# Reordering of work across engines in the mLSTM head loop, the windowed attention units and the Strassen-style gate/up units

A Trainium2 kernel in raw Bass, reviewed for correctness before it was run.

## The reference

~~~python
import jax, jax.numpy as jnp
from jax import lax
import numpy as np
D_MODEL = 2048
BATCH = 1
SEQ = 512
DEPTH = 1
MIX_WIDTH = D_MODEL
MLSTM_WIDTH = MIX_WIDTH // 2
ATTN_WIDTH = MIX_WIDTH - MLSTM_WIDTH
MLSTM_HEADS = 4
MLSTM_HEAD_DIM = MLSTM_WIDTH // MLSTM_HEADS
MLSTM_CHUNK = 128
CONV_WIDTH = 5
ATTN_HEAD_DIM = 128
ATTN_HEADS = ATTN_WIDTH // ATTN_HEAD_DIM
ATTN_KV_HEADS = 2
ATTN_KV_WIDTH = ATTN_KV_HEADS * ATTN_HEAD_DIM
WINDOW = 128
ATTN_BLOCK = 128
ROPE_THETA = 10000.0
D_FF = -(-(8 * D_MODEL) // (3 * 256)) * 256
N_GATES = 4 * MLSTM_HEADS
IN_PROJ = 4 * MLSTM_WIDTH + N_GATES + ATTN_WIDTH + 2 * ATTN_KV_WIDTH
EPS = 1e-6
NEG_INF = -1e30
kernel_name = 'hymba_mlstm_swa_adaln_block'
def rmsnorm(x, g):
    xf = x.astype(jnp.float32)
    y = xf * lax.rsqrt(jnp.mean(xf * xf, axis=-1, keepdims=True) + EPS)
    return (y * g.astype(jnp.float32)).astype(x.dtype)
def head_layernorm(h):
    mu = jnp.mean(h, axis=-1, keepdims=True)
    hc = h - mu
    return hc * lax.rsqrt(jnp.mean(hc * hc, axis=-1, keepdims=True) + EPS)
def rope(t, positions):
    d = t.shape[-1]
    half = d // 2
    inv = ROPE_THETA ** (-jnp.arange(half, dtype=jnp.float32) * 2.0 / d)
    ang = positions.astype(jnp.float32)[..., None] * inv
    cos = jnp.cos(ang)[:, :, None, :]
    sin = jnp.sin(ang)[:, :, None, :]
    tf = t.astype(jnp.float32)
    t1, t2 = tf[..., :half], tf[..., half:]
    return jnp.concatenate([t1 * cos - t2 * sin, t2 * cos + t1 * sin], axis=-1).astype(t.dtype)
def centred_depthwise_conv(u, w, b):
    C = u.shape[-1]
    pad = CONV_WIDTH // 2
    y = lax.conv_general_dilated(u, w.astype(u.dtype)[:, None, :], window_strides=(1,),
                                 padding=[(pad, pad)], dimension_numbers=('NWC', 'WIO', 'NWC'),
                                 feature_group_count=C)
    return y + b.astype(u.dtype)
def mlstm_chunkwise(q, k, v, log_i, log_f):
    B, H, S, d = q.shape
    L = MLSTM_CHUNK
    nc = S // L
    def to_chunks(t):
        return jnp.moveaxis(t.reshape(t.shape[:2] + (nc, L) + t.shape[3:]), 2, 0)
    xs = (to_chunks(q), to_chunks(k), to_chunks(v), to_chunks(log_i), to_chunks(log_f))
    tri = jnp.tril(jnp.ones((L, L), dtype=bool))
    def step(carry, inp):
        C, n, m = carry
        qj, kj, vj, li, lf = inp
        b = jnp.cumsum(lf, axis=-1)
        dmat = jnp.where(tri, b[..., :, None] - b[..., None, :] + li[..., None, :], NEG_INF)
        inter = b + m[..., None]
        m_t = jnp.maximum(inter, jnp.max(dmat, axis=-1))
        w = jnp.exp(dmat - m_t[..., None])
        a = jnp.exp(inter - m_t)
        qk = jnp.einsum('bhtd,bhsd->bhts', qj, kj) * w
        num = a[..., None] * jnp.einsum('bhtd,bhde->bhte', qj, C) + jnp.einsum('bhts,bhse->bhte', qk, vj)
        den = a * jnp.einsum('bhtd,bhd->bht', qj, n) + jnp.sum(qk, axis=-1)
        h = num / jnp.maximum(jnp.abs(den), jnp.exp(-m_t))[..., None]
        bl = b[..., -1]
        g = bl[..., None] - b + li
        m_new = jnp.maximum(bl + m, jnp.max(g, axis=-1))
        sc = jnp.exp(bl + m - m_new)
        wk = jnp.exp(g - m_new[..., None])[..., None] * kj
        C_new = sc[..., None, None] * C + jnp.einsum('bhsd,bhse->bhde', wk, vj)
        n_new = sc[..., None] * n + jnp.sum(wk, axis=-2)
        return (C_new, n_new, m_new), h
    init = (jnp.zeros((B, H, d, d), jnp.float32), jnp.zeros((B, H, d), jnp.float32),
            jnp.zeros((B, H), jnp.float32))
    _, hs = lax.scan(step, init, xs)
    return jnp.moveaxis(hs, 0, 2).reshape(B, H, S, d)
def windowed_gqa(q, k, v, sink):
    B, S, H, d = q.shape
    G = k.shape[2]
    R = H // G
    blk = ATTN_BLOCK
    nb = S // blk
    qb = q.reshape(B, nb, blk, G, R, d)
    pad = ((0, 0), (blk, blk), (0, 0), (0, 0))
    kp = jnp.pad(k, pad).reshape(B, nb + 2, blk, G, d)
    vp = jnp.pad(v, pad).reshape(B, nb + 2, blk, G, d)
    kb = jnp.concatenate([kp[:, :-2], kp[:, 1:-1], kp[:, 2:]], axis=2)
    vb = jnp.concatenate([vp[:, :-2], vp[:, 1:-1], vp[:, 2:]], axis=2)
    s = jnp.einsum('bnqgrd,bnkgd->bngrqk', qb, kb).astype(jnp.float32) * (d ** -0.5)
    qpos = jnp.arange(nb)[:, None] * blk + jnp.arange(blk)[None, :]
    kpos = (jnp.arange(nb)[:, None] - 1) * blk + jnp.arange(3 * blk)[None, :]
    rel = kpos[:, None, :] - qpos[:, :, None]
    valid = (jnp.abs(rel) <= WINDOW) & (kpos[:, None, :] >= 0) & (kpos[:, None, :] < S)
    s = jnp.where(valid[None, :, None, None, :, :], s, NEG_INF)
    sink_l = jnp.broadcast_to(sink.astype(jnp.float32).reshape(G, R)[None, None, :, :, None, None],
                              s.shape[:-1] + (1,))
    p = jax.nn.softmax(jnp.concatenate([s, sink_l], axis=-1), axis=-1)[..., :-1]
    o = jnp.einsum('bngrqk,bnkgd->bnqgrd', p.astype(v.dtype), vb)
    return o.reshape(B, S, H, d)
def hybrid_mixer(h, positions, w_in, b_gates, w_conv, b_conv, g_mlstm_out, sink, g_attn_out, w_out):
    B, S, _ = h.shape
    f32 = jnp.float32
    proj = h @ w_in.astype(h.dtype)
    sizes = [MLSTM_WIDTH, MLSTM_WIDTH, MLSTM_WIDTH, MLSTM_WIDTH, N_GATES, ATTN_WIDTH, ATTN_KV_WIDTH]
    cuts = [int(v) for v in np.cumsum(sizes)]
    mq, mk, mv, mo, gpre, aq, ak, av = jnp.split(proj, cuts, axis=-1)
    qk = jax.nn.silu(centred_depthwise_conv(jnp.concatenate([mq, mk], axis=-1), w_conv, b_conv))
    mq, mk = jnp.split(qk, 2, axis=-1)
    def heads(t):
        return t.reshape(B, S, MLSTM_HEADS, MLSTM_HEAD_DIM).transpose(0, 2, 1, 3).astype(f32)
    q = heads(mq)
    k = heads(mk) * (MLSTM_HEAD_DIM ** -0.5)
    v = heads(mv)
    gates = (gpre.astype(f32) + b_gates.astype(f32)).reshape(B, S, 4, MLSTM_HEADS).transpose(2, 0, 3, 1)
    li_f, lf_f = gates[0], jax.nn.log_sigmoid(gates[1])
    li_b, lf_b = gates[2], jax.nn.log_sigmoid(gates[3])
    h_fwd = mlstm_chunkwise(q, k, v, li_f, lf_f)
    flip = lambda t: jnp.flip(t, axis=2)
    h_bwd = flip(mlstm_chunkwise(flip(q), flip(k), flip(v), flip(li_b), flip(lf_b)))
    hm = head_layernorm(h_fwd + h_bwd).transpose(0, 2, 1, 3).reshape(B, S, MLSTM_WIDTH)
    m_out = (jax.nn.sigmoid(mo.astype(f32)) * hm * g_mlstm_out.astype(f32)).astype(h.dtype)
    aq = rope(aq.reshape(B, S, ATTN_HEADS, ATTN_HEAD_DIM), positions)
    ak = rope(ak.reshape(B, S, ATTN_KV_HEADS, ATTN_HEAD_DIM), positions)
    av = av.reshape(B, S, ATTN_KV_HEADS, ATTN_HEAD_DIM)
    a_out = windowed_gqa(aq, ak, av, sink).reshape(B, S, ATTN_WIDTH)
    a_out = rmsnorm(a_out, g_attn_out)
    return jnp.concatenate([m_out, a_out], axis=-1) @ w_out.astype(h.dtype)
def swiglu(h, w_gate, w_up, w_down):
    return (jax.nn.silu(h @ w_gate.astype(h.dtype)) * (h @ w_up.astype(h.dtype))) @ w_down.astype(h.dtype)
def setup_inputs(seed: int = 0) -> dict:
    key = jax.random.key(seed)
    ks = jax.random.split(key, 20)
    f32 = jnp.float32
    s_d = D_MODEL ** -0.5
    x = jax.random.normal(ks[0], (BATCH, SEQ, D_MODEL), f32)
    c = jax.random.normal(ks[1], (BATCH, D_MODEL), f32)
    positions = (jnp.arange(SEQ, dtype=jnp.int32)[None, :]
                 + jax.random.randint(ks[2], (BATCH, 1), 0, 4096, dtype=jnp.int32))
    w_ada = jax.random.normal(ks[3], (DEPTH, D_MODEL, 6 * D_MODEL), f32) * s_d
    b_ada = 0.02 * jax.random.normal(ks[4], (DEPTH, 6 * D_MODEL), f32)
    g_norm1 = 1.0 + 0.02 * jax.random.normal(ks[5], (DEPTH, D_MODEL), f32)
    g_norm2 = 1.0 + 0.02 * jax.random.normal(ks[6], (DEPTH, D_MODEL), f32)
    w_in = jax.random.normal(ks[7], (DEPTH, D_MODEL, IN_PROJ), f32) * s_d
    f_bias = jnp.linspace(3.0, 6.0, MLSTM_HEADS, dtype=f32)
    zero_b = jnp.zeros((MLSTM_HEADS,), f32)
    base = jnp.concatenate([zero_b, f_bias, zero_b, f_bias])
    b_gates = base[None, :] + 0.1 * jax.random.normal(ks[8], (DEPTH, N_GATES), f32)
    w_conv = jax.random.normal(ks[9], (DEPTH, CONV_WIDTH, 2 * MLSTM_WIDTH), f32) * (CONV_WIDTH ** -0.5)
    b_conv = 0.02 * jax.random.normal(ks[10], (DEPTH, 2 * MLSTM_WIDTH), f32)
    g_mlstm_out = 1.0 + 0.02 * jax.random.normal(ks[11], (DEPTH, MLSTM_WIDTH), f32)
    sink = 0.5 * jax.random.normal(ks[12], (DEPTH, ATTN_HEADS), f32)
    g_attn_out = 1.0 + 0.02 * jax.random.normal(ks[13], (DEPTH, ATTN_WIDTH), f32)
    w_out = jax.random.normal(ks[14], (DEPTH, MIX_WIDTH, D_MODEL), f32) * (MIX_WIDTH ** -0.5)
    w_gate = jax.random.normal(ks[15], (DEPTH, D_MODEL, D_FF), f32) * s_d
    w_up = jax.random.normal(ks[16], (DEPTH, D_MODEL, D_FF), f32) * s_d
    w_down = jax.random.normal(ks[17], (DEPTH, D_FF, D_MODEL), f32) * (D_FF ** -0.5)
    g_final = 1.0 + 0.02 * jax.random.normal(ks[18], (D_MODEL,), f32)
    return {'x': x, 'c': c, 'positions': positions, 'w_ada': w_ada, 'b_ada': b_ada,
            'g_norm1': g_norm1, 'g_norm2': g_norm2, 'w_in': w_in, 'b_gates': b_gates,
            'w_conv': w_conv, 'b_conv': b_conv, 'g_mlstm_out': g_mlstm_out, 'sink': sink,
            'g_attn_out': g_attn_out, 'w_out': w_out, 'w_gate': w_gate, 'w_up': w_up,
            'w_down': w_down, 'g_final': g_final}
def reference(x, c, positions, w_ada, b_ada, g_norm1, g_norm2, w_in, b_gates, w_conv, b_conv,
              g_mlstm_out, sink, g_attn_out, w_out, w_gate, w_up, w_down, g_final):
    for l in range(DEPTH):
        mod = jax.nn.silu(c) @ w_ada[l].astype(c.dtype) + b_ada[l].astype(c.dtype)
        sh1, sc1, gt1, sh2, sc2, gt2 = [t[:, None, :] for t in jnp.split(mod, 6, axis=-1)]
        h = rmsnorm(x, g_norm1[l]) * (1.0 + sc1) + sh1
        x = x + gt1 * hybrid_mixer(h, positions, w_in[l], b_gates[l], w_conv[l], b_conv[l],
                                   g_mlstm_out[l], sink[l], g_attn_out[l], w_out[l])
        h = rmsnorm(x, g_norm2[l]) * (1.0 + sc2) + sh2
        x = x + gt2 * swiglu(h, w_gate[l], w_up[l], w_down[l])
    return rmsnorm(x, g_final)
_drawn_inputs = setup_inputs
def setup_inputs(seed=0):
    import zlib
    import numpy as np
    out = dict(_drawn_inputs(seed))
    spreads = {}
    factors = {'g_norm1': 8.0,
     'g_norm2': 4.296,
     'b_conv': 8.0,
     'g_mlstm_out': 8.0,
     'sink': 8.0,
     'g_attn_out': 6.919,
     'g_final': 2.819}
    for name, (base, spread) in spreads.items():
        noise = np.random.default_rng([zlib.crc32(name.encode()), seed]).standard_normal(out[name].shape)
        drawn = base * np.exp(spread * noise) if base else spread * noise
        out[name] = __import__('jax').numpy.asarray(drawn.astype(out[name].dtype))
    for name, factor in factors.items():
        out[name] = (out[name] * factor).astype(out[name].dtype)
    return out
~~~

## The kernel before

This version passed the check below.

Parts that the change does not touch are left out, as marked.

~~~python
from contextlib import ExitStack
import numpy as np
import concourse.bass as bass
from concourse import mybir
F32 = mybir.dt.float32
F32R = mybir.dt.float32r
I32 = mybir.dt.int32
ALU = mybir.AluOpType
ACT = mybir.ActivationFunctionType
AX = mybir.AxisListType
P = 128
D = 2048
S = 512
KT = D // P
TB = S // P
HEADS = 4
HD = 256
CONV = 5
AH = 8
AD = 128
GATES = 16
FF = 5632
CH = 512
NCH = FF // CH
SLOT = 2048
EPS = 1e-6
NEG = -1e30
MAGIC = 1.5 * 2.0 ** 23
TWO_PI = 2.0 * np.pi
# ... lines 30 to 32 left out
PI_SAFE = 3.1415925
COL_AK = 4 * 1024 + GATES + 1024
COL_AV = COL_AK + 256
COL_G = 4 * 1024
COL_AQ = COL_G + GATES
C_G1, C_G2, C_GF, C_BC, C_GM, C_GA, C_C, C_BA, C_WC, C_END = 0, 16, 32, 48, 64, 72, 80, 96, 192, 272
PAIRS = [(i, j) for i in range(TB) for j in range(i + 1)]
PAIR = {p: n for n, p in enumerate(PAIRS)}
GR = 36
class Chain:
    def __init__(self, eng, sem):
        self.eng, self.sem, self.base, self.n = eng, sem, 0, 0
    def link(self, ins):
        ins.then_inc(self.sem, 1)
        self.n += 1
        self.eng.wait_ge(self.sem, self.base + self.n)
    def enter(self, iteration, first, each):
        self.start, self.each = self.base + self.n, each
        self.base, self.n = iteration * each + (self.start - first * each), 0
# ... lines 52 to 54 left out
def program(nc, x, c, positions, w_ada, b_ada, g1, g2, w_in, b_gates, w_conv, b_conv, gm, sink, ga,
            w_out, w_gate, w_up, w_down, gf, rope_inv, out, x1_keep, aT_keep):
    ctx = ExitStack()
    with ctx:
# ... lines 59 to 112 left out
        HT, HK = S // 2, KT // 2
# ... lines 114 to 144 left out
        SK_AT = [mix + 32768, mix + 40960, mix + 49152, big + 49152, big + 57344, mix, mix + 16384, mix + 8192]
# ... lines 146 to 157 left out
        RAW = [[nraw[0][:, 0:2 * S], nraw[0][:, 2 * S:4 * S], acc[:, 0:2 * S]],
               [nraw[1][:, 0:2 * S], nraw[1][:, 2 * S:4 * S], acc[:, 2 * S:4 * S]]]
        T2K = [araw[j // 2][:, (j % 2) * 2 * S:(j % 2 + 1) * 2 * S] for j in range(4)]
        EHI = [nhi[e // 2][:, (e % 2) * 2 * S:(e % 2 + 1) * 2 * S] for e in range(4)]
        ELO = [nlo[e // 2][:, (e % 2) * 2 * S:(e % 2 + 1) * 2 * S] for e in range(4)]
# ... lines 163 to 169 left out
        ps = [ctx.enter_context(nc.psum_tensor(f"ps{i}", [P, S], F32)) for i in range(8)]
        def sem(name):
            return ctx.enter_context(nc.semaphore(name))
# ... lines 173 to 208 left out
        usum_ok, uhi_ok, ulo_ok, u_used = map(sem, ["usum_ok", "uhi_ok", "ulo_ok", "u_used"])
        x1_ok, mid_ok, end_ok, mg_ok, vg_ok, a1_ok, a0_ok, tr_ps, tr_sb = map(
            sem, ["x1_ok", "mid_ok", "end_ok", "mg_ok", "vg_ok", "a1_ok", "a0_ok", "tr_ps", "tr_sb"])
        at_st = [sem("at_st0"), sem("at_st1")]
        dw_ld = [sem("dw_ld0"), sem("dw_ld1")]
# ... lines 214 to 217 left out
        NB = 47
        NC_ = 16
        RING = [fr0, fr1, araw[0], araw[1]]
        FRONT = 8
        FCOLS = 3 * HD
        FBANK = (0, 1, 2, 3, 6, 7)
        PAIR_PE = 7
        PE_AT = 2
        ADA0 = 56
        ROPE = [convin[:, i, 2:2 + S] for i in range(4)] + [sigo[:, i, :] for i in range(2)] + \
               [qk[:, i, :] for i in range(4)]
        QH, KG = ROPE[2:], ROPE[:2]
        UNITS = [(n, h) for h in range(AH) for n in range(TB)]
        M_AT = [u for u in range(1, 32) if u not in (11, 15, 19, 23, 27)]
        TWO_BANKS = 12
        EARLY = 4
        SUM1, SUM2 = KT - 3, KT - 1
        NU = NCH - 1
        def entries(n):
            if n < 3:
                return [("P1", n, 3 * n), ("P5", n, 3 * n + 1), ("P7", n, 3 * n + 2)]
            if n == 3:
                return [("P1", 3, 9), ("P5", 3, 10)] + [("P6", j, 11 + j) for j in range(4)] + [("P7", 3, 15)]
            return [("P2", n - 4, 4 + 3 * n), ("P4", n - 4, 5 + 3 * n), ("P3", n - 4, 6 + 3 * n)]
        def sum_no(j, name):
            return 13 + j if name == "P4" else 3 * j + {"P5": 1, "P7": 2, "P6": 3}[name]
        LAST_OF = [2, 5, 8, 15, 18, 21, 24, 27]
        BANK = {"P1": 0, "P2": 0, "P7": 2, "P4": 2, "P5": 4, "P3": 4, "P6": 6}
        def v_bank(u):
            return 7 if u % 2 and u < TWO_BANKS else 3
        LATE_OP = [0, 1, 2, 3, 4, 4, 5, 5, 7, 7, 8, 8, 9, 9, 10, 10, 11, 11, 12, 12, 13, 13, 14, 15]
        LATE_LD = [0, 1, 2, 3, 4, 4] + [LATE_OP[n - 2] + 2 for n in range(6, 24)]
        def c_bank(u):
            return 4 * ((u + 1) % 2)
        def blocks(n):
            return [k for k in (n - 1, n, n + 1) if 0 <= k < TB]
        def tile_done(h, g, i):
            if isinstance(h, int) and h == 0:
                return 21 + i if g == 3 else 15 + (2 * g + i) // 3
            return h * 16 + (4 * g + 9 + i)
        def w3(t, k):
            return t[:].rearrange("p (k c) -> p k c", k=k)
        block = ctx.enter_context(nc.Block())
        @block.sync
# ... lines 262 to 390 left out
        def _(pool):
# ... lines 392 to 406 left out
            def lo(s, par):
                pool.wait_ge(whi_ok, s + 1)
                pool.tensor_tensor(wlo[par][:], wraw[par][:], whi[par][:].bitcast(F32), ALU.subtract)\
                    .then_inc(wlo_ok, 1)
            def body(h, mixing, steps=8, last=NB):
                for j in range(steps):
                    if not isinstance(h, int) or 5 + 8 * h + j < last:
# ... lines 414 to 439 left out
        def _(act):
            A = nc.scalar.activation
# ... lines 442 to 504 left out
            def exp_minus_m():
                act.wait_ge(gcol_sb, 1)
                A(acol[:, 10 * GR:14 * GR], acol[:, 10 * GR:14 * GR], ACT.Exp, scale=-1.0).then_inc(em_ok, 1)
            def evac(dst, bank, n):
                act.wait_ge(w_used, n)
                A(dst, ps[bank][:], ACT.Copy).then_inc(proj_sb, 1)
            def o_gate(h, kind):
                if kind == "head" and not (isinstance(h, int) and h == 0):
                    act.wait_ge(mT_ok, h)
                elif kind == "tail":
                    act.wait_ge(mT_ok, 4)
                for i in range(2):
                    act.wait_ge(w_used, tile_done(h, 3, i))
                    A(sigo[:, i, :], ps[2 + i][:], ACT.Sigmoid if kind == "head" else ACT.Copy).then_inc(proj_sb, 1)
            def exps(m, i, base):
                act.wait_ge(md_ok, base + i + 1)
# ... lines 521 to 531 left out
            def rot(k):
                if k >= 2:
                    act.wait_ge(rope_ok, k - 1)
                act.wait_ge(proj_sb, (33, 34, 35, 36, 39, 40, 41, 42, 43, 44)[k])
                R = Pt[:, k % 2, 0:4, :].rearrange("p a b -> p (a b)")
                A(R[0:64, :], ROPE[k][64:P, :], ACT.Copy)
# ... lines 538 to 543 left out
            def turned_v(h):
                act.wait_ge(vtr_ps, h + 1)
                for i in range(2):
                    A(V[:, 2 * i:2 * i + 2, 0:HD], ps[4 + i][:].rearrange("p (c e) -> p c e", c=2), ACT.Copy)\
                        .then_inc(v_ok, 1)
            def first():
                act.wait_ge(w_used, 14)
                hi(8, 0, 9)
# ... lines 552 to 570 left out
            def body(h, kind, steps=8):
                mixing = kind in ("head", "tail")
                m = h - 1
                for j in range(steps):
                    s2 = h * 8 + (5 + j)
                    if not isinstance(h, int) or 13 < s2 < NB:
                        act.wait_ge(w_used, h * 16 + (8 + 2 * j))
                        hi(s2, (3 + j) % 2, h * 4 + ((3 + j) // 2 + 6))
                    if j == 0 and not (isinstance(h, int) and h == 1):
                        o_gate(m, "tail" if kind == "end" else "head")
                    if j == 0 and mixing:
                        for d in range(2):
                            act.wait_ge(bc_ps, h)
                            A(bc[:, d, :], ps[6 + d][:], ACT.Copy).then_inc(bc_sb, 1)
                    if j < 4 and mixing:
                        exps(m, j, m * 4)
                    if j == 1 and isinstance(h, int) and h == 1:
                        trig_tables()
                    if j == 2:
                        if kind == "head":
                            act.wait_ge(conv_ok, h * 4)
                        for i in range(2):
                            evac(qk[:, i, :] if kind == "end" else convin[:, i, 2:2 + S], i, tile_done(h, 0, i))
                    if j == 4:
                        for i in range(2):
                            evac(convin[:, 2 + i, 2:2 + S], 2 + i, tile_done(h, 1, i))
                    if kind == "head" and j in (5, 6):
                        conv_sigmoids(h, j)
                    if kind == "tail" and j in (5, 6):
                        if j == 5:
                            act.wait_ge(num_ps, 16)
                        rot(2 * (j - 5))
                        rot(2 * (j - 5) + 1)
                    if j == 6 and kind != "first":
                        if mixing:
                            act.wait_ge(ht_ps, h)
                        for i in range(2):
                            evac(vT[:, i, :], i, tile_done(h, 2, i))
                    if j == 7:
                        turned_v(h)
                    if kind == "end" and j in (1, 3):
                        rot(j + 3)
                        rot(j + 4)
            first()
            body(1, "head")
            with act.Fori(2, HEADS) as h:
                body(h, "head")
            body(4, "tail")
            body(5, "end", steps=4)
# ... lines 620 to 626 left out
            m_high(1)
            evac(qk[:, 2, :], 2, tile_done(5, 1, 0))
            vhi(0, 0, 16)
            evac(qk[:, 3, :], 3, tile_done(5, 1, 1))
            def pt_copy(u):
                n, _ = UNITS[u]
# ... lines 633 to 637 left out
            for u, (n, hh) in enumerate(UNITS):
                w = len(blocks(n)) * P
                act.wait_ge(nm_ok, u + 1)
                if u >= 2:
                    act.wait_ge(pt_ps, u - 1)
                A(pr[:, u % 2, 0:w], sc[:, u % 2, 0:w], ACT.Exp, scale=-1.0, bias=sm[:, u, 0:1],
                  accum_out=sm[:, u, 1:2]).then_inc(ex_ok, 1)
                A(sm[:, u, 2:3], sinkb[:, hh:hh + 1], ACT.Exp, bias=sm[:, u, 0:1]).then_inc(es_ok, 1)
                if u >= 1:
                    pt_copy(u - 1)
                if u == 3:
                    vhi(1, 1, 16)
                elif u in (8, 12):
                    rot(u // 4 + 6)
                elif u == 24:
                    act.wait_ge(v_used, 4)
                    vhi(2, 0, 32)
            pt_copy(31)
            for n in range(TB):
                act.wait_ge(ao_ok, 29 + n)
                if n:
                    act.wait_ge(assq_ok, n)
                A(ajunk[:], aout[:, n, :], ACT.Square, accum_out=ssq[:, n:n + 1]).then_inc(assq_ok, 1)
# ... lines 661 to 727 left out
            def gate_low(u):
# ... lines 729 to 733 left out
                else:
                    for t in range(2):
                        act.wait_ge(end_ok, 6 * u - 12 + (t + 1))
                        A(mg[:, t, :], mg[:, t, :], ACT.Silu).then_inc(mg_ok, 1)
            def gate_high(u):
                for t in range(2):
                    if isinstance(u, int) and u == 1:
                        A(vg[:, t, :], ps[2 + t][:], ACT.Silu).then_inc(vg_ok, 1)
                    else:
                        act.wait_ge(end_ok, 6 * u - 10 + (t + 1))
                        A(vg[:, t, :], vg[:, t, :], ACT.Silu).then_inc(vg_ok, 1)
            def keep_x(u):
# ... lines 746 to 749 left out
            def turned(u, half, rows):
                act.wait_ge(tr_ps, 2 * u - 1 + (1 - half))
                for b in range(2):
                    A(stT[half][:, 2 * b:2 * b + 2, :], ps[6 + b][:].rearrange("p (q t) -> p q t", q=2), ACT.Copy)\
                        .then_inc(tr_sb, 1)
                act.wait_ge(tr_sb, 4 * u - 4 + (2 if half else 4))
                act.dma_start(aT_keep[rows, :, half * HT:(half + 1) * HT], stT[half][:]).then_inc(at_st[half], 16)
            def unit(u, rows):
                for n in range(8):
                    for name, j, e in entries(n):
                        entry_hi(u, j, name, e)
                        if e == (1 if isinstance(u, int) else 2):
                            gate_low(u)
                        if e == 3:
                            gate_high(u)
                        if e == 8:
                            turned(u, 1, rows)
                        if e == 11:
                            turned(u, 0, rows)
# ... lines 769 to 803 left out
        def _(dve):
            V_ = nc.vector
# ... lines 806 to 811 left out
            dve.wait_ge(silu_ok, 1)
            def ada_op(n, slot, ld, cnt, kt, first):
                dve.wait_ge(ada_ld[ld], cnt)
                if first:
# ... lines 816 to 994 left out
            def combine(m, j):
# ... lines 996 to 1011 left out
                if j == TB - 1:
                    V_.tensor_scalar(ve, mv.rearrange("p (c k) -> p c k", k=2)[:, :, 1], EPS, None, ALU.add)\
                        .then_inc(var_ok, 1)
            def layer_norm(m):
                dve.wait_ge(rs_ok, m + 1)
                for j in range(TB):
# ... lines 1018 to 1020 left out
            def mlstm_out(m):
                dve.wait_ge(ht_ps, m + 1)
                dve.wait_ge(proj_sb, m * 8 + 8)
                for d in range(2):
                    last = V_.scalar_tensor_tensor(
# ... lines 1026 to 1028 left out
            def conv(h, t):
                dve.wait_ge(proj_sb, h * 8 + (2 if t < 2 else 4))
                tile = h * 2 + (t if t < 2 else 6 + t)
                ch.link(V_.tensor_scalar(qk[:, t, :], convin[:, t, 0:S], cols[:, bass.ds(tile + C_WC, 1)],
# ... lines 1033 to 1045 left out
            def rope(k):
# ... lines 1047 to 1049 left out
                R = Pt[:, k % 2, 0:4, :].rearrange("p a b -> p (a b)")
                ch.link(V_.tensor_tensor(ROPE[k], ROPE[k], cosT[:], ALU.mult))
                ch.link(V_.tensor_tensor(R, R, sinT[:], ALU.mult))
                V_.tensor_tensor(ROPE[k], ROPE[k], R, ALU.add).then_inc(rope_ok, 1)
            def ada_b(par, m_base, j, kt, first, cnt):
                dve.wait_ge(ada_ld[2 + par], cnt)
                if first:
                    V_.tensor_scalar(acc[:], araw[par][:], csil[:, kt:kt + 1], None, ALU.mult).then_inc(ada_acc, 1)
                else:
# ... lines 1059 to 1070 left out
            def body(h, kind, steps=8):
                mixing = kind in ("head", "tail")
                m = h - 1
                for j in range(steps):
                    for i in (range(2 * j, 2 * j + 2) if kind == "end" else
                              {0: (), 1: (0, 1), 2: (2,), 3: (3,), 4: (4, 5), 5: (6, 7)}.get(j, ())):
                        if kind == "end" and i < 6:
                            ada_b(i % 2, 32, i, 8 + i, i == 0, 16 * (14 + 16 + i // 2 + 1))
                        elif kind == "end":
                            m_low(i - 6)
                        else:
                            ada_b(i % 2, h * 8 - 8, i, i, i == 0, h * 64 + 16 * (14 - 4 + i // 2 + 1))
                    if mixing and j < 4:
                        diag(m, j)
                    if mixing and 1 <= j <= 4:
                        combine(m, j - 1)
                    if mixing and j < 4:
                        weigh(m, j)
                    if mixing and j == 5:
                        layer_norm(m)
                    if mixing and j == 6:
                        mlstm_out(m)
                    if kind == "head" and j in (5, 6):
                        conv_pair(h, 2 * (j - 5))
                    if kind == "tail" and j in (5, 6):
                        rope(2 * (j - 5))
                        rope(2 * (j - 5) + 1)
                    if kind == "end" and j == 1:
                        rope(4)
                        rope(5)
                    if kind == "head" and j == 7:
                        select(h)
                    if kind != "end" and j == 7:
                        ada_take(h, h + 1, 6)
            front_lo(8, SLOT)
# ... lines 1106 to 1117 left out
            trig_end()
            body(1, "head")
            LINKS = 8 * TB + 4 * 4
            with dve.Fori(2, HEADS) as h:
                ch.enter(h, 2, LINKS)
                body(h, "head")
            ch.leave(HEADS - 2)
            body(4, "tail")
# ... lines 1126 to 1133 left out
                bl = blocks(n)
                w = len(bl) * P
                m0 = (bl[0] - n + 1) * P
                dve.wait_ge(as_ps, u + 1)
                if u >= 2:
                    dve.wait_ge(ex_ok, u - 1)
                V_.tensor_tensor_reduce(out=sc[:, u % 2, 0:w], in0=ps[u % 2][:, 0:w], in1=mask3[:, m0:m0 + w],
                                        scale=-AD ** -0.5, scalar=nsink[:, hh:hh + 1], op0=ALU.add, op1=ALU.min,
                                        accum_out=sm[:, u, 0:1]).then_inc(nm_ok, 1)
            ROPE_AT = {5: 6, 10: 7, 14: 8, 18: 9}
            def head_out(u):
                n, hh = UNITS[u]
                dve.wait_ge(es_ok, u + 1)
                ch.link(V_.tensor_tensor(sm[:, u, 3:4], sm[:, u, 1:2], sm[:, u, 2:3], ALU.add))
                ch.link(V_.reciprocal(sm[:, u, 3:4], sm[:, u, 3:4]))
                dve.wait_ge(pv_ps, u + 1)
                if hh == 0 and n == 0:
                    dve.wait_ge(mlo_ok, 2)
                V_.tensor_scalar(aout[:, n, hh * AD:(hh + 1) * AD], ps[v_bank(u)][:, 0:AD], sm[:, u, 3:4], None,
# ... lines 1153 to 1156 left out
                V_.tensor_tensor(nlo[v % 2][:], nraw[v % 2][:], nhi[v % 2][:].bitcast(F32), ALU.subtract)\
                    .then_inc(wlo_ok, 1)
            def ada_late(n):
                ada_b(n % 2, 40, n, 8 + n % 8, n % 8 == 0, 16 * (14 + 20 + n // 2 + 1))
            early_lo(0)
            for u in range(32):
                softmax_in(u)
                if u >= 3:
                    head_out(u - 3)
                if u in (0, 1):
                    ada_b(u, 32, 6 + u, 14 + u, False, 16 * (14 + 16 + 4))
                elif u == 6:
                    ada_take(5, 2 + 6, 6)
                elif u == 7:
                    dve.wait_ge(modp_ok, 9)
                    add_bias(2)
                elif u in ROPE_AT:
                    rope(ROPE_AT[u])
                elif u in (12, 16, 20, 24):
                    ada_late(u // 4 - 3)
                elif u == 8:
                    early_lo(1)
                elif u == 26:
                    early_lo(2)
            for u in range(29, 32):
                head_out(u)
            dve.wait_ge(assq_ok, TB)
            V_.tensor_scalar(ve, ssq, 1.0 / (AH * AD), EPS, ALU.mult, ALU.add).then_inc(ams_ok, 1)
            dve.wait_ge(ars_ok, 1)
            for n in range(TB):
# ... lines 1187 to 1198 left out
            for v in range(2, NC_):
# ... lines 1200 to 1214 left out
                if v < NC_ - 1:
                    vlo(v + 3, v % 2)
            def join_squares(n, sq, done=False):
                if n == 0:
                    dve.wait_ge(ssum_ok, sq)
# ... lines 1220 to 1287 left out
            def weight_sum(u, j, name):
# ... lines 1289 to 1296 left out
                elif name == "P7":
                    dve.wait_ge(u_ld[j % 2][2], 32 * u - 32 + 16 * (j // 2 + 1))
                    dve.wait_ge(usum_ok, 16 * u - 16 + sum_no(j, "P5"))
                else:
                    dve.wait_ge(usum_ok, 16 * u - 16 + sum_no(j, "P5"))
                    if isinstance(u, int) and j == 0:
                        dve.wait_ge(v_used, 96)
                V_.tensor_tensor(dst, in0, in1, ALU.add).then_inc(usum_ok, 1)
            def sum_low(u):
                dve.wait_ge(u_used, 28 * u - 30)
                dve.wait_ge(x1_ok, 2 * u - 2)
                for t in range(2):
                    V_.tensor_tensor(mg[:, t, :], ps[t][:], mg[:, t, :], ALU.add).then_inc(end_ok, 1)
            def sum_high(u):
                dve.wait_ge(u_used, 28 * u - 29)
                dve.wait_ge(mid_ok, 8 * u - 12)
                for t in range(2):
                    V_.tensor_tensor(vg[:, t, :], ps[2 + t][:], vg[:, t, :], ALU.add).then_inc(end_ok, 1)
            def sum_up(u):
                dve.wait_ge(u_used, 28 * u - 28)
                dve.wait_ge(mid_ok, 8 * u - 8)
                for t in range(2):
                    V_.tensor_tensor(u2b[:, t, :], ps[4 + t][:], u2b[:, t, :], ALU.add).then_inc(end_ok, 1)
            def join_high(u):
                for t in range(2):
                    dve.wait_ge(vg_ok, 2 * u - 2 + (t + 1))
                    V_.tensor_tensor(vg[:, t, :], ps[6 + t][:] if isinstance(u, int) and u == 1 else c22[:, t, :],
                                     vg[:, t, :], ALU.mult).then_inc(a1_ok, 1)
            def join_low(u):
                for t in range(2):
                    dve.wait_ge(mg_ok, 2 * u - 2 + (t + 1))
                    if isinstance(u, int) and u == 1:
                        V_.tensor_tensor(mg[:, t, :], ps[4 + t][:], mg[:, t, :], ALU.mult).then_inc(a0_ok, 1)
                    else:
                        dve.wait_ge(end_ok, 6 * u - 8 + (t + 1))
                        V_.tensor_tensor(mg[:, t, :], mg[:, t, :], u2b[:, t, :], ALU.mult).then_inc(a0_ok, 1)
            def middle_y(u):
# ... lines 1334 to 1342 left out
                    dve.wait_ge(mid_ok, 8 * u - 8 + (t + 1))
                    V_.tensor_tensor(vg[:, t, :], ps[2 + t][:], u2b[:, t, :], ALU.add).then_inc(mid_ok, 1)
                for t in range(2):
                    dve.wait_ge(mid_ok, 8 * u - 6 + (t + 1))
                    V_.tensor_tensor(c22[:, t, :], ps[4 + t][:], vg[:, t, :], ALU.subtract).then_inc(mid_ok, 1)
                    V_.tensor_tensor(u2b[:, t, :], ps[4 + t][:], u2b[:, t, :], ALU.subtract).then_inc(mid_ok, 1)
            def unit(u):
                later = not (isinstance(u, int) and u == 1)
                for n in range(8):
                    for name, j, e in entries(n):
                        if name == "P4":
                            weight_sum(u, j, "P4")
                        entry_lo(u, j, name, e)
                        if name == "P1":
                            for s in ("P5", "P7", "P6"):
                                weight_sum(u, j, s)
                        if e == 1 and later:
                            sum_low(u)
                        if e == 2 and later:
                            sum_high(u)
                            sum_up(u)
                        if e == 4:
                            join_high(u)
                        if e == (6 if later else 1):
                            join_low(u)
                        if e == 17:
                            middle_y(u)
                        if e == 18:
                            middle_zw(u)
# ... lines 1372 to 1374 left out
            def down_lo(d):
# ... lines 1376 to 1378 left out
                if d == 0:
                    sum_low(NCH)
                dve.wait_ge(dhi_ok, 2 * d + 2)
                V_.tensor_tensor(nlo[d % 2][:], nraw[d % 2][:], nhi[d % 2][:].bitcast(F32), ALU.subtract).then_inc(dlo_ok, 1)
# ... lines 1383 to 1425 left out
        def _(pe):
            def mm3(o, w_hi, w_lo, m_hi, m_lo, first, last):
                pe.matmul(o, w_hi, m_hi, start=first, stop=False)
                pe.matmul(o, w_hi, m_lo, start=False, stop=False)
# ... lines 1430 to 1439 left out
            def x_block(tb):
                pe.wait_ge(xn_ok, tb + 1)
                for q in range(4):
# ... lines 1443 to 1447 left out
                    last.then_inc(xT_ps, 1)
            def ada_sums(hidx, bank, part=range(KT)):
                if part[0] == 0:
                    pe.wait_ge(ada_acc, hidx * 8 + 8)
# ... lines 1452 to 1521 left out
            def slot(h, j):
                par, g, kk = (1 + j) % 2, j // 2, j % 2
                pe.wait_ge(wlo_ok, h * 8 + (4 + j))
                for i in range(2):
                    bank = 2 * (g % 2) + i
                    if kk == 0:
                        pe.wait_ge(proj_sb, h * 8 + (2 * g + i - 3))
                    for k in range(8):
                        last = mm3(ps[bank][:], w3(whi[par], 8)[:, k, i * P:(i + 1) * P],
# ... lines 1531 to 1533 left out
            def gate_select():
                pe.wait_ge(gate_sb, 1)
                pe.matmul(ps[5][0:64, :], selI[:], gsb[:], start=True, stop=True)
                pe.matmul(ps[4][0:64, :], selZ[:], gsb[:], start=True, stop=True).then_inc(gate_sel, 1)
            def gate_columns():
                pe.wait_ge(arow_ok, 1)
# ... lines 1540 to 1572 left out
            def turn_h(m):
                pe.wait_ge(hn_ok, m + 1)
                for d in range(2):
                    for i in range(TB):
                        last = pe.transpose(ps[4 + d][:, i * P:(i + 1) * P], hm[:, i, d * P:(d + 1) * P], ident[:])
                last.then_inc(ht_ps, 1)
            def turn_v(h, mixing):
                pe.wait_ge(proj_sb, h * 8 + 6)
                if mixing:
                    pe.wait_ge(mT_ok, h)
# ... lines 1583 to 1586 left out
                last.then_inc(vtr_ps, 1)
            def body(h, kind, steps=8, after=0):
                mixing = kind in ("head", "tail")
                m = h - 1
                for j in range(steps):
# ... lines 1592 to 1601 left out
                    if mixing and 0 <= n < 4:
                        scores(m, n)
                    if j == 6 and mixing:
                        pe.wait_ge(num_used, h * 4)
                        turn_h(m)
                    if j == 6:
                        ada_sums(h + 6, 6)
                    if j == 7:
                        turn_v(h, mixing)
            for kk in range(2):
                pe.wait_ge(wlo_ok, 10 + kk)
                for i in range(2):
                    if kk == 0:
                        pe.wait_ge(proj_sb, 3 + i)
                    for k in range(8):
                        kt = 8 * kk + k
# ... lines 1618 to 1621 left out
                    if kk == 0 and i == 0:
                        gate_select()
            body(1, "head", after=1)
            with pe.Fori(2, HEADS) as h:
                body(h, "head")
            body(4, "tail")
            body(5, "end", steps=4)
            def att_scores(u):
                n, hh = UNITS[u]
                pe.wait_ge(rope_ok, hh + 3)
                if u == 0:
                    pe.wait_ge(proj_sb, 44)
                if u >= 2:
                    pe.wait_ge(nm_ok, u - 1)
                bl = blocks(n)
                pe.matmul(ps[u % 2][:, 0:len(bl) * P], QH[hh][:, n * P:(n + 1) * P],
                          KG[hh // 4][:, bl[0] * P:(bl[-1] + 1) * P], start=True, stop=True).then_inc(as_ps, 1)
            def att_turn(u):
                n, hh = UNITS[u]
                pe.wait_ge(ex_ok, u + 1)
                if u >= 1:
                    pe.wait_ge(pt_sb, u)
                for b in range(len(blocks(n))):
                    last = pe.transpose(ps[2][:, b * P:(b + 1) * P], pr[:, u % 2, b * P:(b + 1) * P], ident[:])
                last.then_inc(pt_ps, 1)
            def att_values(u):
                n, hh = UNITS[u]
                g = hh // 4
                bl = blocks(n)
                pe.wait_ge(pt_sb, u + 1)
                if u == 0:
                    pe.wait_ge(v_ok, 10)
                elif u >= 2:
                    pe.wait_ge(ao_ok, u - 1 if u <= TWO_BANKS else u)
                for b, k in enumerate(bl):
                    last = pe.matmul(ps[v_bank(u)][:, 0:AD], prT[:, u % 2, b * P:(b + 1) * P],
                                     V[:, k, g * AD:(g + 1) * AD], start=(b == 0), stop=(b == len(bl) - 1))
                last.then_inc(pv_ps, 1)
            def m_piece(n):
                v, i, k = n // 16, n // 4 % 4, n % 4
                if n == 0:
# ... lines 1663 to 1670 left out
                last = mm3(ps[c_bank(0) + i][:], w3(nhi[v], 4)[:, k, i * P:(i + 1) * P],
                           w3(nlo[v], 4)[:, k, i * P:(i + 1) * P], o_hi[:, 4 * v + k, :], o_lo[:, 4 * v + k, :],
                           v == 0 and k == 0, False)
                if k == 3:
                    last.then_inc(v_used, 1)
            att_scores(0)
            att_scores(1)
            piece = 0
            for u in range(32):
                att_turn(u)
                if u + 2 < 32:
                    att_scores(u + 2)
                if u in M_AT:
                    m_piece(piece)
                    piece += 1
                if u in (2, 3):
                    if u == 2:
                        pe.wait_ge(modp_ok, 8)
                    ada_sums(11, 6, range(8 * u - 16, 8 * u - 8))
                if u >= 1:
                    att_values(u - 1)
            att_values(31)
            while piece < 32:
                m_piece(piece)
                piece += 1
            pe.wait_ge(ao_ok, 32)
            pe.wait_ge(aon_ok, TB)
            for k in range(8):
# ... lines 1699 to 1703 left out
            def turn_x(u, bank=None):
# ... lines 1705 to 1712 left out
                last.then_inc(ct_ps, 1)
            def vslot(par, v, o, m_hi, m_lo, k0, first, last_, bank_free=None, tile_ready=None):
                if isinstance(v, int) and v < EARLY:
                    pe.wait_ge(wlo_ok, NB + v + 1)
                else:
# ... lines 1718 to 1792 left out
            def a_block(name, k, t):
                part = slice(t * P, t * P + P)
                if name in ("P1", "P2", "P4"):
                    hi, lo = {"P1": (q1_hi, q1_lo), "P2": (q2_hi, q2_lo), "P4": (q4_hi, q4_lo)}[name]
                    return hi[:, k, part], lo[:, k, part]
                blk = {"P5": 0, "P6": 1, "P7": 2, "P3": 3}[name]
                return sk_hi[k][:, blk, part], sk_lo[k][:, blk, part]
            def entry(u, j, name, e):
                pe.wait_ge(ulo_ok, 28 * u - 28 + (e + 1))
# ... lines 1802 to 1815 left out
                    pe.wait_ge(tr_sb, 4 * u - 2)
                for q in range(TB):
                    for t in range(2):
                        last = pe.transpose(ps[6 + q // 2][:, q % 2 * HT + t * P:q % 2 * HT + (t + 1) * P],
                                            src[:, t, q * P:(q + 1) * P], ident[:])
                last.then_inc(tr_ps, 1)
            def unit(u):
                head = isinstance(u, int) and u == 1
                for n in range(8):
                    for name, j, e in entries(n):
                        if e == 0:
                            if head:
                                pe.wait_ge(mg_ok, 2)
                            else:
                                pe.wait_ge(end_ok, 6 * u - 10)
                        elif e == 1:
                            if head:
                                pe.wait_ge(a0_ok, 2)
                            else:
                                pe.wait_ge(end_ok, 6 * u - 6)
                        elif e == 2:
                            if head:
                                pe.wait_ge(vg_ok, 2)
                            else:
                                pe.wait_ge(end_ok, 6 * u - 8)
                        elif e == 11:
                            pe.wait_ge(tr_sb, 4 * u)
                        elif e == 16:
                            pe.wait_ge(x1_ok, 2 * u)
                        elif e == 17:
                            pe.wait_ge(mid_ok, 8 * u - 4)
                        elif e == 18:
                            pe.wait_ge(mid_ok, 8 * u)
                        entry(u, j, name, e)
# ... lines 1850 to 1863 left out
            for d in range(4 * NCH):
                u, c0 = d // NCH, d % NCH
                pe.wait_ge(dlo_ok, 2 * d + 2)
                for i in range(4):
                    if c0 == 0:
                        if u == 0:
                            pe.wait_ge(*((end_ok, 6 * NCH - 10) if i < 2 else (end_ok, 6 * NCH - 8)))
                        elif u == 1:
                            pe.wait_ge(a0_ok, 2 * NCH)
# ... lines 1873 to 1889 left out
_INS = ["x", "c", "positions", "w_ada", "b_ada", "g_norm1", "g_norm2", "w_in", "b_gates", "w_conv", "b_conv",
# ... lines 1891 to 1900 left out
def kernel(**inputs):
# ... lines 1902 to 1905 left out
    for name in _INS:
        a = np.ascontiguousarray(inputs[name])
        arrays[f"in_{name}"] = a
        args.append(nc.dram_tensor(f"in_{name}", a.shape, mybir.dt.from_np(a.dtype), kind="ExternalInput").ap())
    t = rope_constants()
    arrays["rope_constants"] = t
    args.append(nc.dram_tensor("rope_constants", t.shape, F32, kind="ExternalInput").ap())
    args.append(nc.dram_tensor("out", (1, S, D), F32, kind="ExternalOutput").ap())
    args.append(nc.dram_tensor("x1_keep", (P, KT, S), F32, kind="Internal").ap())
    args.append(nc.dram_tensor("aT_keep", (NCH * P, TB, S), F32, kind="Internal").ap())
# ... lines 1916 to 1919 left out
~~~

## The change

The change shortens stalls where engines hand work to each other. In later gate/up units P7 goes ahead of P5, so the PE can start on the PSUM pair that DVE releases first. DVE moves the bank sums ahead of the low-part splits. In the head loop the layer norm and the value evacuation move earlier. In attention the first scores are allowed to start before the last projection tiles are evacuated, while rope, the adaLN accumulation and the w_out splits move to later units.

~~~diff
--- before.py
+++ after.py
@@ -232,9 +232,11 @@
         TWO_BANKS = 12
         EARLY = 4
         SUM1, SUM2 = KT - 3, KT - 1
         NU = NCH - 1
-        def entries(n):
+        def entries(n, head=True):
+            if n == 0 and not head:
+                return [("P1", 0, 0), ("P7", 0, 1), ("P5", 0, 2)]
             if n < 3:
                 return [("P1", n, 3 * n), ("P5", n, 3 * n + 1), ("P7", n, 3 * n + 2)]
             if n == 3:
                 return [("P1", 3, 9), ("P5", 3, 10)] + [("P6", j, 11 + j) for j in range(4)] + [("P7", 3, 15)]
@@ -593,16 +595,20 @@
                             evac(qk[:, i, :] if kind == "end" else convin[:, i, 2:2 + S], i, tile_done(h, 0, i))
                     if j == 4:
                         for i in range(2):
                             evac(convin[:, 2 + i, 2:2 + S], 2 + i, tile_done(h, 1, i))
+                    if j == 6 and kind == "head":
+                        act.wait_ge(ht_ps, h)
+                        for i in range(2):
+                            evac(vT[:, i, :], i, tile_done(h, 2, i))
                     if kind == "head" and j in (5, 6):
                         conv_sigmoids(h, j)
                     if kind == "tail" and j in (5, 6):
                         if j == 5:
                             act.wait_ge(num_ps, 16)
                         rot(2 * (j - 5))
                         rot(2 * (j - 5) + 1)
-                    if j == 6 and kind != "first":
+                    if j == 6 and kind != "head":
                         if mixing:
                             act.wait_ge(ht_ps, h)
                         for i in range(2):
                             evac(vT[:, i, :], i, tile_done(h, 2, i))
@@ -644,12 +650,12 @@
                   accum_out=sm[:, u, 1:2]).then_inc(ex_ok, 1)
                 A(sm[:, u, 2:3], sinkb[:, hh:hh + 1], ACT.Exp, bias=sm[:, u, 0:1]).then_inc(es_ok, 1)
                 if u >= 1:
                     pt_copy(u - 1)
-                if u == 3:
+                if u == 7:
                     vhi(1, 1, 16)
-                elif u in (8, 12):
-                    rot(u // 4 + 6)
+                elif u in (12, 16):
+                    rot(u // 4 + 5)
                 elif u == 24:
                     act.wait_ge(v_used, 4)
                     vhi(2, 0, 32)
             pt_copy(31)
@@ -755,9 +761,9 @@
                 act.wait_ge(tr_sb, 4 * u - 4 + (2 if half else 4))
                 act.dma_start(aT_keep[rows, :, half * HT:(half + 1) * HT], stT[half][:]).then_inc(at_st[half], 16)
             def unit(u, rows):
                 for n in range(8):
-                    for name, j, e in entries(n):
+                    for name, j, e in entries(n, isinstance(u, int)):
                         entry_hi(u, j, name, e)
                         if e == (1 if isinstance(u, int) else 2):
                             gate_low(u)
                         if e == 3:
@@ -1078,17 +1084,17 @@
                             ada_b(i % 2, 32, i, 8 + i, i == 0, 16 * (14 + 16 + i // 2 + 1))
                         elif kind == "end":
                             m_low(i - 6)
                         else:
+                            if mixing and i == 7:
+                                layer_norm(m)
                             ada_b(i % 2, h * 8 - 8, i, i, i == 0, h * 64 + 16 * (14 - 4 + i // 2 + 1))
                     if mixing and j < 4:
                         diag(m, j)
                     if mixing and 1 <= j <= 4:
                         combine(m, j - 1)
                     if mixing and j < 4:
                         weigh(m, j)
-                    if mixing and j == 5:
-                        layer_norm(m)
                     if mixing and j == 6:
                         mlstm_out(m)
                     if kind == "head" and j in (5, 6):
                         conv_pair(h, 2 * (j - 5))
@@ -1139,9 +1145,9 @@
                     dve.wait_ge(ex_ok, u - 1)
                 V_.tensor_tensor_reduce(out=sc[:, u % 2, 0:w], in0=ps[u % 2][:, 0:w], in1=mask3[:, m0:m0 + w],
                                         scale=-AD ** -0.5, scalar=nsink[:, hh:hh + 1], op0=ALU.add, op1=ALU.min,
                                         accum_out=sm[:, u, 0:1]).then_inc(nm_ok, 1)
-            ROPE_AT = {5: 6, 10: 7, 14: 8, 18: 9}
+            ROPE_AT = {10: 6, 13: 7, 17: 8, 21: 9}
             def head_out(u):
                 n, hh = UNITS[u]
                 dve.wait_ge(es_ok, u + 1)
                 ch.link(V_.tensor_tensor(sm[:, u, 3:4], sm[:, u, 1:2], sm[:, u, 2:3], ALU.add))
@@ -1162,20 +1168,21 @@
             for u in range(32):
                 softmax_in(u)
                 if u >= 3:
                     head_out(u - 3)
-                if u in (0, 1):
-                    ada_b(u, 32, 6 + u, 14 + u, False, 16 * (14 + 16 + 4))
-                elif u == 6:
+                if u in (3, 5):
+                    i = (u + 9) // 2
+                    ada_b(i % 2, 32, i, 8 + i, False, 16 * (14 + 16 + 4))
+                elif u == 8:
                     ada_take(5, 2 + 6, 6)
-                elif u == 7:
+                elif u == 9:
                     dve.wait_ge(modp_ok, 9)
                     add_bias(2)
                 elif u in ROPE_AT:
                     rope(ROPE_AT[u])
                 elif u in (12, 16, 20, 24):
                     ada_late(u // 4 - 3)
-                elif u == 8:
+                elif u == 11:
                     early_lo(1)
                 elif u == 26:
                     early_lo(2)
             for u in range(29, 32):
@@ -1348,19 +1355,20 @@
                     V_.tensor_tensor(u2b[:, t, :], ps[4 + t][:], u2b[:, t, :], ALU.subtract).then_inc(mid_ok, 1)
             def unit(u):
                 later = not (isinstance(u, int) and u == 1)
                 for n in range(8):
-                    for name, j, e in entries(n):
+                    for name, j, e in entries(n, not later):
                         if name == "P4":
                             weight_sum(u, j, "P4")
+                        if e == 1 and later:
+                            sum_low(u)
+                        if e == 2 and later:
+                            sum_high(u)
                         entry_lo(u, j, name, e)
                         if name == "P1":
                             for s in ("P5", "P7", "P6"):
                                 weight_sum(u, j, s)
-                        if e == 1 and later:
-                            sum_low(u)
                         if e == 2 and later:
-                            sum_high(u)
                             sum_up(u)
                         if e == 4:
                             join_high(u)
                         if e == (6 if later else 1):
@@ -1628,10 +1636,8 @@
             body(5, "end", steps=4)
             def att_scores(u):
                 n, hh = UNITS[u]
                 pe.wait_ge(rope_ok, hh + 3)
-                if u == 0:
-                    pe.wait_ge(proj_sb, 44)
                 if u >= 2:
                     pe.wait_ge(nm_ok, u - 1)
                 bl = blocks(n)
                 pe.matmul(ps[u % 2][:, 0:len(bl) * P], QH[hh][:, n * P:(n + 1) * P],
@@ -1640,8 +1646,10 @@
                 n, hh = UNITS[u]
                 pe.wait_ge(ex_ok, u + 1)
                 if u >= 1:
                     pe.wait_ge(pt_sb, u)
+                else:
+                    pe.wait_ge(proj_sb, 43)
                 for b in range(len(blocks(n))):
                     last = pe.transpose(ps[2][:, b * P:(b + 1) * P], pr[:, u % 2, b * P:(b + 1) * P], ident[:])
                 last.then_inc(pt_ps, 1)
             def att_values(u):
@@ -1649,8 +1657,9 @@
                 g = hh // 4
                 bl = blocks(n)
                 pe.wait_ge(pt_sb, u + 1)
                 if u == 0:
+                    pe.wait_ge(proj_sb, 44)
                     pe.wait_ge(v_ok, 10)
                 elif u >= 2:
                     pe.wait_ge(ao_ok, u - 1 if u <= TWO_BANKS else u)
                 for b, k in enumerate(bl):
@@ -1682,12 +1691,12 @@
                     att_scores(u + 2)
                 if u in M_AT:
                     m_piece(piece)
                     piece += 1
-                if u in (2, 3):
-                    if u == 2:
+                if u in (6, 7):
+                    if u == 6:
                         pe.wait_ge(modp_ok, 8)
-                    ada_sums(11, 6, range(8 * u - 16, 8 * u - 8))
+                    ada_sums(11, 6, range(8 * u - 48, 8 * u - 40))
                 if u >= 1:
                     att_values(u - 1)
             att_values(31)
             while piece < 32:
@@ -1821,9 +1830,9 @@
                 last.then_inc(tr_ps, 1)
             def unit(u):
                 head = isinstance(u, int) and u == 1
                 for n in range(8):
-                    for name, j, e in entries(n):
+                    for name, j, e in entries(n, head):
                         if e == 0:
                             if head:
                                 pe.wait_ge(mg_ok, 2)
                             else:
@@ -1831,14 +1840,14 @@
                         elif e == 1:
                             if head:
                                 pe.wait_ge(a0_ok, 2)
                             else:
-                                pe.wait_ge(end_ok, 6 * u - 6)
+                                pe.wait_ge(end_ok, 6 * u - 8)
                         elif e == 2:
                             if head:
                                 pe.wait_ge(vg_ok, 2)
                             else:
-                                pe.wait_ge(end_ok, 6 * u - 8)
+                                pe.wait_ge(end_ok, 6 * u - 6)
                         elif e == 11:
                             pe.wait_ge(tr_sb, 4 * u)
                         elif e == 16:
                             pe.wait_ge(x1_ok, 2 * u)
~~~

## The check

The check is the build for the chip, then a run in the instruction-level simulator with its race detector on. The run must end, and the outputs must be finite and agree with the reference within bounds. The ways it can end:

A. it passes
B. a data race: two accesses to the same memory (SBUF, PSUM or DRAM) that nothing orders, a PSUM bank conflict among them
C. a semaphore race: a wait that different increments can meet, or an increment or clear that is not ordered with a wait and can change what the wait sees
D. deadlock or hang: instructions wait on each other for ever, whether the build finds the cycle, the simulator stops, or the run times out
E. NaN or inf turns up in an output or on the way
F. wrong values: finite, but they differ from the reference by more than the check allows
G. a read of memory that was never written or still holds another tile's data, or an access out of bounds
H. the build refuses the kernel: no space, an operand or instruction that the hardware rules do not allow, or a check of the builder such as low-precision accumulation
I. the chip stops the program with an error

## The review, before the run

**Gate/up units, `end_ok`.** Per later unit DVE still increments in the order `sum_low`, `sum_high`, `sum_up`, reaching 6u-10, 6u-8 and 6u-6.
- PE e=1 is now P7 on banks 2–3 and waits for 6u-8. PE e=2 is P5 on banks 4–5 and waits for 6u-6. Both match `BANK`.
- The sums wait only for the previous unit (`u_used` 28u-30, 28u-29, 28u-28), so moving two of them before `entry_lo` closes no cycle.
- ACT, DVE and PE all pass a consistent head flag, given that u=1 is the only unit called with a Python integer.
- `LAST_OF[0]` stays 2. `sum_no` goes by name, and both P5 and P7 sums are issued at P1. The sync loads are not shown. They are safe if they wait by `LAST_OF`.

**Head loop.** The vT evacuation now precedes `conv_sigmoids(h, 6)`.
- It needs slot (h,5), and `hi` at j=6 already waited for slot (h,6).
- It also needs `ht_ps`, which depends on `layer_norm` at DVE j=5, ahead of both conv pairs. There is no cycle.
- The `proj_sb` order (8h+5, 8h+6) is unchanged. Swapping `layer_norm` with the eighth `ada_b` keeps the link count.

**Attention side work.**
- `rot(8)` at ACT u=12 needs `rope_ok` 7, given at DVE u=10. `rot(9)` at u=16 needs 8, given at u=13.
- Scores for heads 4 to 7 are issued at PE u=14, 18, 22 and 26. Their ropes run at DVE u=10, 13, 17 and 21.
- `ada_b` 6 and 7 run at DVE u=3 and 5, before `ada_sums` at PE u=6 and 7. `ada_take` follows at DVE u=8.
- `m_piece(8)` reuses bank 6 at PE u=9. It follows `att_turn(9)`, whose `ex_ok` 10 descends from `softmax_in(9)`, which is after the take.
- `early_lo(1)` at u=11 is well before piece 16 at PE u=20.

**Start of attention, banks 0 and 1.** This deserves the least trust. The `proj_sb` counts at the end of the projection are:
- 37, 38: vT
- 39, 40: sigo, from banks 2 and 3
- 41, 42: `qk[:, 0]` and `qk[:, 1]`, from `ps[0]` and `ps[1]` at ACT `body(5, "end")` j=2
- 43, 44: `qk[:, 2]` and `qk[:, 3]`, from banks 2 and 3

Before the change, `att_scores(0)` waited for 44, which covered all four banks. Now `att_scores(0)` and `att_scores(1)` overwrite `ps[0]` and `ps[1]` behind only `pe.wait_ge(rope_ok, hh + 3)`, which is 3 for both. The new waits for 43 and 44 sit in `att_turn(0)` and `att_values(0)`, after both score matmuls.

The other possible orderings of those scores after evacuations 41 and 42 do not hold:
- `rope_ok` 3 comes from `rope(2)` in the tail body, whose rot precedes `body(5)` on ACT.
- `slot(5, 2)` waits for `proj_sb` 40 + (2 + i - 3), that is 39 and 40. `slot(5, 3)` has no `proj_sb` wait.
- `slot(5, 3)` needs `wlo_ok` 47, hence `hi(46)`. ACT issues that at j=1, before the j=2 evacuations.
- `softmax_in` and `ex_ok` come downstream of the scores.

So ACT's reads of `ps[0]` and `ps[1]` and PE's writes have no happens-before edge in the visible code. In time the evacuations probably finish during `slot(5, 3)`, so values would likely be right. A detector that follows semaphores should still report the pair. Only a hidden PE wait in the "end" body could rescue it. Ironically, `ex_ok` 1 already implies 44 by ACT's order, so the two added waits are redundant.

**Numerics, shapes, build.** No operand, dtype or arithmetic changes. The matmul set is the same, and only the order of independent banks moves.

Chances: A 0.21, B 0.65, C 0.03, D 0.05, E 0.01, F 0.02, G 0.01, H 0.01, I 0.01.

Forecast: B

## The result

The version failed with a data race.

~~~text
PsumBankConflict: PSUM bank conflict (core 0): PE WRITE(ps0) and the earlier Activation READ(ps0) both use PSUM bank 0, partitions 0-31, and nothing orders them: the earlier instruction is Activation instruction #285 and engine PE is only synchronized with Activation instructions through #280. Two engines may not access one 2048-byte PSUM bank within the same 32-partition quadrant at the same time, reads included and whether or not their bytes overlap (here partitions 0-127 on Activation and 0-127 on PE): the bank is one single-ported RAM per partition and the hardware does not arbitrate. On trn2 the NEFF runs to completion and NRT reports TRAINIUM_NC_ERROR_TYPE_PSUM_COLLISION (NRT_EXEC_COMPLETED_WITH_ERR, code 1004), a colliding read can return corrupted data and a colliding Activation or DVE write is mostly dropped; measured for every pairing of a PE write, an Activation read or write and a DVE read or write in one block, clean across quadrants and across banks. Order the two with a semaphore wait, or put them on different banks. (neuron-cc's scheduler fences such pairs, in a pass concourse does not run; Tile serializes the accesses to each PSUM bank.)
Prior Instruction I-1735 : ACT Activation wait:S[w_used]>=89 out=[dt.float32@qk_92_set:[[2048, 128], [1, 512]]] in=[dt.float32@ps0_set:[[512, 128], [1, 512]], 0, 1, 0] func=ActivationFunctionType.Copy  update:S[proj_sb]++1
Current Instruction I-8211 :  PE Matmult wait:S[rope_ok]>=3 out=[dt.float32@ps0_set:[[512, 128], [1, 256]]] in=[dt.float32@convin_93_set+2:[[2064, 128], [1, 256]], dt.float32@convin_93_set+1034:[[2064, 128], [1, 128]]] start_tensor_calc=True stop_tensor_calc=True tile_size=(128, 128) tile_position=(0, 0)  update:S[as_ps]++1
~~~

## The repair

A later version passed the same check. Against the failing version:

~~~diff
--- before.py
+++ after.py
@@ -1631,18 +1631,20 @@
                         gate_select()
             body(1, "head", after=1)
             with pe.Fori(2, HEADS) as h:
                 body(h, "head")
             body(4, "tail")
             body(5, "end", steps=4)
             def att_scores(u):
                 n, hh = UNITS[u]
                 pe.wait_ge(rope_ok, hh + 3)
+                if u == 0:
+                    pe.wait_ge(proj_sb, 42)
                 if u >= 2:
                     pe.wait_ge(nm_ok, u - 1)
                 bl = blocks(n)
                 pe.matmul(ps[u % 2][:, 0:len(bl) * P], QH[hh][:, n * P:(n + 1) * P],
                           KG[hh // 4][:, bl[0] * P:(bl[-1] + 1) * P], start=True, stop=True).then_inc(as_ps, 1)
             def att_turn(u):
                 n, hh = UNITS[u]
                 pe.wait_ge(ex_ok, u + 1)
                 if u >= 1:
~~~

## Why

**The fault.** The change deletes two lines from `att_scores`: `if u == 0:` and `pe.wait_ge(proj_sb, 44)`. It adds `pe.wait_ge(proj_sb, 43)` in `att_turn(0)` and `pe.wait_ge(proj_sb, 44)` in `att_values(0)`. Those cover banks 2 and 3, where the transpose and the value product write. Nothing replaces the wait for banks 0 and 1, where `ps[u % 2]` puts the first two score matmuls.

**The ACT side.** The prior instruction waits for `w_used` 89. `tile_done(5, 0, 0)` is 5·16 + (4·0 + 9 + 0) = 89. It is therefore the first evacuation of `body(5, "end", steps=4)` at j = 2, `evac(qk[:, i, :] if kind == "end" else ...)` with i = 0, which reads `ps[0]`. Each head adds eight to `proj_sb`. The two `sigo` copies bring it to 39 and 40, this read makes it 41, and the read of `ps[1]` makes it 42. The last two `qk` evacuations make 43 and 44.

**The PE side.** The current instruction waits for `rope_ok` 3 and writes 256 columns of `ps0`. Its operands are `convin` at offsets 2 and 1034. A `convin` row is 516 elements wide (2064 = 4·516), so these are tile 0 (`KG[0]`) and tile 2 (`QH[0]`). `blocks(0)` has two entries, block 0 itself and block 1, hence 2·128 columns. This is `att_scores(0)`.

**Why nothing orders them.**
- `rope_ok` 3 comes from `rope(2)` in the tail body. The ACT `rot(2)` that feeds it precedes the whole end body.
- PE's last `proj_sb` wait in the visible slots is in `slot(5, 2)`, for 39 and 40.
- `slot(5, 3)` waits for `wlo_ok` 47, which leads back to `hi(46)`. ACT issues that at j = 1, before the evacuations of j = 2.
- The `w_used` wait makes ACT follow PE's projection writes. It does not make PE's next write follow ACT's read.

The tool agrees: PE is synchronized with ACT "only" through #280, and the read is #285. That also shows that no wait in the omitted lines helps.

**The repair.** It puts back `if u == 0:` with `pe.wait_ge(proj_sb, 42)` before the first score matmul. Count 42 means both the `ps[0]` and the `ps[1]` reads have completed. `att_scores(1)` follows on the same engine, so one wait serves both banks. Later scores already wait for `nm_ok`, the DVE read of the same bank.

This is a cure: the missing edge from the reader to the next writer now exists. It still lets the scores start before evacuations 43 and 44, where the passing version before the change waited for all four.

**What had no part.** The repair touches nothing else, and the repaired version passed. The new entry order, the moved bank sums, the moved layer norm and value evacuation, and the shifted rope and adaLN work are therefore not at fault. The 43 and 44 waits stay. They look redundant, since `ex_ok` 1 follows both evacuations in ACT order. Running without them is not run.

**Not settled.** The tool stopped at bank 0. That `att_scores(1)` has the same conflict on bank 1 follows from the code but no run shows it. Nor does any run show whether the two accesses overlap in time.

## On a chip

It can do harm on a chip if the accesses come close: the tool message and the Trainium skill's page "PSUM — Partial Sum Buffer" say that a PE write meeting a ScalarE read in one bank and quadrant raises a collision error (status 1004) and that the read can return wrong data. By the code, a score matmul that ran before the copy would also replace the first 256 columns of the projection that becomes `qk[:, 0, :]`, the query of head 4. No chip run or timing is shown, so how often this would happen is open.

## The review in hindsight

The review forecast B and named the pair the tool reported. The deciding step was to number the evacuations by bank and see which banks the relocated waits still cover: "Now `att_scores(0)` and `att_scores(1)` overwrite `ps[0]` and `ps[1]` behind only `pe.wait_ge(rope_ok, hh + 3)`".

It then closed the indirect routes one at a time: `rope_ok` 3, the `proj_sb` waits of `slot(5, 2)`, and `wlo_ok` 47 through `hi(46)`. That turned a suspicion into a missing edge. The one doubt it kept about this pair, a hidden PE wait in the "end" body, was a fair one, since those lines are left out. The tool's message answered it.

The long list of moved work it called safe also held, as the repaired version passed with all of it in place. Its remark that "values would likely be right" is a guess about timing that no run tests.

## What to carry to other kernels

When one wait on a counting semaphore is split into later, finer waits, list every buffer the old count protected and find the new wait that stands before the first reuse of each one. A semaphore that says an operand is ready does not by itself say whether the destination PSUM bank has been read out. Follow indirect semaphores back to the exact instruction on the other engine, because it helps only if that instruction is the read in question or comes after it.
